# Placement of the deferred RMS-norm statistic inside the first wave of a streamed matmul phase

A Trainium2 kernel in Tile, reviewed for correctness before it was run.

## The reference

~~~python
import math
import jax, jax.numpy as jnp
from jax import lax
import numpy as np
D_MODEL = 2048
BATCH = 1
SEQ = 256
DEPTH = 1
N_META = 16
POOL_WINDOWS = (2, 4, 8, 16)
POOL_GROUP = 256
POOL_WIDTH = POOL_GROUP * len(POOL_WINDOWS)
MLA_HEADS = 16
Q_LORA = 512
KV_LORA = 512
QK_NOPE = 128
QK_ROPE = 64
V_DIM = 128
QK_DIM = QK_NOPE + QK_ROPE
MLA_WIDTH = MLA_HEADS * V_DIM
ROPE_THETA = 10000.0
SOFTMAX_SCALE = QK_DIM ** -0.5
D_FF = 5632
Q_BLOCK = 128
EPS = 1e-6
SPLITS = (POOL_WIDTH,
          POOL_WIDTH + Q_LORA,
          POOL_WIDTH + Q_LORA + KV_LORA,
          POOL_WIDTH + Q_LORA + KV_LORA + QK_ROPE,
          POOL_WIDTH + Q_LORA + KV_LORA + QK_ROPE + D_MODEL)
IN_COLS = POOL_WIDTH + Q_LORA + KV_LORA + QK_ROPE + 2 * D_MODEL
kernel_name = 'hybrid_pool_mla_macaron_block'
def _rmsnorm(x, gain):
    x32 = x.astype(jnp.float32)
    y = x32 * lax.rsqrt(jnp.mean(x32 * x32, axis=-1, keepdims=True) + EPS)
    return (y * gain.astype(jnp.float32)).astype(x.dtype)
def _swiglu(h, w_gu, w_down):
    g, u = jnp.split(h @ w_gu, 2, axis=-1)
    return (jax.nn.silu(g) * u) @ w_down
def _rope_tables(L, dtype):
    pos = jnp.arange(L, dtype=jnp.float32)
    inv = ROPE_THETA ** (-jnp.arange(0, QK_ROPE, 2, dtype=jnp.float32) / QK_ROPE)
    ang = pos[:, None] * inv[None, :]
    ang = jnp.concatenate([ang, ang], axis=-1)
    return jnp.cos(ang).astype(dtype), jnp.sin(ang).astype(dtype)
def _rotate(x, cos, sin):
    x1, x2 = jnp.split(x, 2, axis=-1)
    return x * cos + jnp.concatenate([-x2, x1], axis=-1) * sin
def _multiscale_pool(u, pool_w, pool_scale):
    B, L, _ = u.shape
    u32 = u.astype(jnp.float32)
    cs = jnp.concatenate([jnp.zeros_like(u32[:, :1]), jnp.cumsum(u32, axis=1)], axis=1)
    hi = jnp.arange(1, L + 1)
    outs = []
    for g, w in enumerate(POOL_WINDOWS):
        csg = cs[..., g * POOL_GROUP:(g + 1) * POOL_GROUP]
        lo = jnp.maximum(hi - w, 0)
        cnt = (hi - lo).astype(jnp.float32)[None, :, None]
        mean = (csg[:, hi] - csg[:, lo]) / cnt
        outs.append(mean - u32[..., g * POOL_GROUP:(g + 1) * POOL_GROUP])
    d = jnp.stack(outs, axis=2).astype(u.dtype)
    y = jnp.einsum('blgc,gcd->blgd', d, pool_w).reshape(B, L, POOL_WIDTH)
    return y * pool_scale
def _attend_block(q_blk, q_pos, k, v, k_pos):
    s = jnp.einsum('bqhd,bkhd->bhqk', q_blk, k, preferred_element_type=jnp.float32) * SOFTMAX_SCALE
    mask = k_pos[None, :] <= q_pos[:, None]
    s = jnp.where(mask[None, None], s, jnp.float32(-1e30))
    p = jax.nn.softmax(s, axis=-1).astype(v.dtype)
    return jnp.einsum('bhqk,bkhd->bqhd', p, v)
def _mla(c_q, c_kv, k_rope, q_a_norm, w_q_b, kv_a_norm, w_kv_b, cos, sin):
    B, L, _ = c_q.shape
    q = (_rmsnorm(c_q, q_a_norm) @ w_q_b).reshape(B, L, MLA_HEADS, QK_DIM)
    q_nope, q_pe = jnp.split(q, [QK_NOPE], axis=-1)
    q_pe = _rotate(q_pe, cos[:, None, :], sin[:, None, :])
    kv = (_rmsnorm(c_kv, kv_a_norm) @ w_kv_b).reshape(B, L, MLA_HEADS, QK_NOPE + V_DIM)
    k_nope, v = jnp.split(kv, [QK_NOPE], axis=-1)
    k_pe = _rotate(k_rope, cos, sin)
    q = jnp.concatenate([q_nope, q_pe], axis=-1)
    k = jnp.concatenate([k_nope, jnp.broadcast_to(k_pe[:, :, None, :], (B, L, MLA_HEADS, QK_ROPE))], axis=-1)
    pos = jnp.arange(L)
    o_meta = _attend_block(q[:, :N_META], pos[:N_META], k[:, :N_META], v[:, :N_META], pos[:N_META])
    n_blk = (L - N_META) // Q_BLOCK
    q_real = q[:, N_META:].reshape(B, n_blk, Q_BLOCK, MLA_HEADS, QK_DIM).transpose(1, 0, 2, 3, 4)
    pos_real = pos[N_META:].reshape(n_blk, Q_BLOCK)
    o_real = lax.map(lambda a: _attend_block(a[0], a[1], k, v, pos), (q_real, pos_real))
    o_real = o_real.transpose(1, 0, 2, 3, 4).reshape(B, L - N_META, MLA_HEADS, V_DIM)
    o = jnp.concatenate([o_meta, o_real], axis=1)
    return o.reshape(B, L, MLA_WIDTH)
def _hybrid_mixer(h, w_in, pool_w, pool_scale, w_pool_o, q_a_norm, w_q_b, kv_a_norm, w_kv_b,
                  w_mla_o, w_out, cos, sin):
    z = h @ w_in
    u_pool, c_q, c_kv, k_rope, g_pool, g_mla = jnp.split(z, SPLITS, axis=-1)
    y_pool = _multiscale_pool(u_pool, pool_w, pool_scale) @ w_pool_o
    y_mla = _mla(c_q, c_kv, k_rope, q_a_norm, w_q_b, kv_a_norm, w_kv_b, cos, sin) @ w_mla_o
    y = jax.nn.sigmoid(g_pool) * y_pool + jax.nn.sigmoid(g_mla) * y_mla
    return y @ w_out
def setup_inputs(seed: int = 0) -> dict:
    key = jax.random.key(seed)
    ks = jax.random.split(key, 32)
    def dense(k, shape, fan_in):
        return jax.random.normal(k, shape, jnp.float32) * (fan_in ** -0.5)
    def gain(k, shape):
        return 1.0 + 0.1 * jax.random.normal(k, shape, jnp.float32)
    return {
        'x': jax.random.normal(ks[0], (BATCH, SEQ, D_MODEL), jnp.float32),
        'meta_tokens': jax.random.normal(ks[1], (N_META, D_MODEL), jnp.float32),
        'norm_ffn1_pre': gain(ks[2], (DEPTH, D_MODEL)),
        'norm_ffn1_post': gain(ks[3], (DEPTH, D_MODEL)),
        'ffn1_w_gu': dense(ks[4], (DEPTH, D_MODEL, 2 * D_FF), D_MODEL),
        'ffn1_w_down': dense(ks[5], (DEPTH, D_FF, D_MODEL), D_FF),
        'norm_mix_pre': gain(ks[6], (DEPTH, D_MODEL)),
        'norm_mix_post': gain(ks[7], (DEPTH, D_MODEL)),
        'w_in': dense(ks[8], (DEPTH, D_MODEL, IN_COLS), D_MODEL),
        'pool_w': dense(ks[9], (DEPTH, len(POOL_WINDOWS), POOL_GROUP, POOL_GROUP), POOL_GROUP),
        'pool_scale': gain(ks[10], (DEPTH, POOL_WIDTH)),
        'w_pool_o': dense(ks[11], (DEPTH, POOL_WIDTH, D_MODEL), POOL_WIDTH),
        'q_a_norm': gain(ks[12], (DEPTH, Q_LORA)),
        'w_q_b': dense(ks[13], (DEPTH, Q_LORA, MLA_HEADS * QK_DIM), Q_LORA),
        'kv_a_norm': gain(ks[14], (DEPTH, KV_LORA)),
        'w_kv_b': dense(ks[15], (DEPTH, KV_LORA, MLA_HEADS * (QK_NOPE + V_DIM)), KV_LORA),
        'w_mla_o': dense(ks[16], (DEPTH, MLA_WIDTH, D_MODEL), MLA_WIDTH),
        'w_out': dense(ks[17], (DEPTH, D_MODEL, D_MODEL), D_MODEL),
        'norm_ffn2_pre': gain(ks[18], (DEPTH, D_MODEL)),
        'norm_ffn2_post': gain(ks[19], (DEPTH, D_MODEL)),
        'ffn2_w_gu': dense(ks[20], (DEPTH, D_MODEL, 2 * D_FF), D_MODEL),
        'ffn2_w_down': dense(ks[21], (DEPTH, D_FF, D_MODEL), D_FF),
    }
def reference(x, meta_tokens, norm_ffn1_pre, norm_ffn1_post, ffn1_w_gu, ffn1_w_down,
              norm_mix_pre, norm_mix_post, w_in, pool_w, pool_scale, w_pool_o,
              q_a_norm, w_q_b, kv_a_norm, w_kv_b, w_mla_o, w_out,
              norm_ffn2_pre, norm_ffn2_post, ffn2_w_gu, ffn2_w_down):
    B = x.shape[0]
    meta = jnp.broadcast_to(meta_tokens.astype(x.dtype)[None], (B, N_META, D_MODEL))
    h = jnp.concatenate([meta, x], axis=1)
    L = h.shape[1]
    cos, sin = _rope_tables(L, h.dtype)
    for i in range(DEPTH):
        h = h + 0.5 * _rmsnorm(_swiglu(_rmsnorm(h, norm_ffn1_pre[i]), ffn1_w_gu[i], ffn1_w_down[i]),
                               norm_ffn1_post[i])
        m = _hybrid_mixer(_rmsnorm(h, norm_mix_pre[i]), w_in[i], pool_w[i], pool_scale[i], w_pool_o[i],
                          q_a_norm[i], w_q_b[i], kv_a_norm[i], w_kv_b[i], w_mla_o[i], w_out[i], cos, sin)
        h = h + _rmsnorm(m, norm_mix_post[i])
        h = h + 0.5 * _rmsnorm(_swiglu(_rmsnorm(h, norm_ffn2_pre[i]), ffn2_w_gu[i], ffn2_w_down[i]),
                               norm_ffn2_post[i])
    return h[:, N_META:]
_drawn_inputs = setup_inputs
def setup_inputs(seed=0):
    import zlib
    import numpy as np
    out = dict(_drawn_inputs(seed))
    spreads = {}
    factors = {'q_a_norm': 4.507, 'kv_a_norm': 3.482, 'pool_scale': 3.089}
    for name, (base, spread) in spreads.items():
        noise = np.random.default_rng([zlib.crc32(name.encode()), seed]).standard_normal(out[name].shape)
        drawn = base * np.exp(spread * noise) if base else spread * noise
        out[name] = __import__('jax').numpy.asarray(drawn.astype(out[name].dtype))
    for name, factor in factors.items():
        out[name] = (out[name] * factor).astype(out[name].dtype)
    return out
~~~

## The kernel before

This version passed the check below.

~~~python
import math
from contextlib import ExitStack
import numpy as np
import concourse.bass as bass
import concourse.tile as tile
from concourse import mybir
F32 = mybir.dt.float32
F32R = mybir.dt.float32r
AF = mybir.ActivationFunctionType
ALU = mybir.AluOpType
P = 128
DM = 2048
NMETA = 16
L = 272
R = 256
KD = DM // P
DFF = 5632
KF = DFF // P
HEADS = 16
EPS = 1e-6
SCALE = 192.0 ** -0.5
WINDOWS = (2, 4, 8, 16)
CH, PT = 8, 4
RAW, HL = 4, 6
WARM = (3, 3)
GAP, SPACE, WAVE = 4, 12, 7
EARLY = 6
G_F1PRE, G_F1POST, G_MPRE, G_MPOST, G_F2PRE, G_F2POST = (16 * i for i in range(6))
G_PS, G_QA, G_KVA = 96, 104, 108
NG = 112
C_COS, C_SIN, C_MASK, C_KPE, C_FREE = 0, 272, 544, 960, 1232
SLOT = KD * L
class Nothing:
    def __getattr__(self, name):
        return self
    def __getitem__(self, key):
        return self
    def __call__(self, *args, **kwargs):
        return self
    def __enter__(self):
        return self
    def __exit__(self, *args):
        return False
class Weights:
    def __init__(self, nc, raw, parts, src, order, tick):
        self.nc, self.raw, self.parts, self.src, self.tick = nc, raw, parts, src, tick
        self.plan = order
        self.total = 0 if order is None else -(-len(order) // CH)
        self.order = []
        self.loaded, self.split = {}, {}
        self.n_loaded = self.n_split = self.n_low = 0
        self.most = 1 << 30
    def load(self, upto):
        while self.n_loaded < min(upto, self.total):
            c = self.n_loaded
            t = self.raw.tile([P, CH * P], F32, tag="raw", name=f"raw{c}")
            step = PT * P if c == 0 else CH * P
            for a in range(0, CH * P, step):
                self.nc.sync.dma_start(t[:, a : a + step], self.src[c, :, a : a + step])
            self.loaded[c] = t
            self.n_loaded += 1
    def divide(self, upto):
        nc = self.nc
        n = PT * P
        while self.n_split < min(upto, self.most, self.total * CH // PT):
            p = self.n_split
            c, half = divmod(p, CH // PT)
            t = self.loaded[c][:, half * n : (half + 1) * n]
            hi = self.parts.tile([P, n], F32R, tag="hi", name=f"hi{p}")
            lo = self.parts.tile([P, n], F32R, tag="lo", name=f"lo{p}")
            nc.scalar.activation(hi, t, AF.Copy)
            self.split[p] = (hi, lo, t)
            self.n_split += 1
            self.lower(p if p < EARLY else p - 1)
    def keep(self, on):
        self.most = len(self.order) // PT + HL if on else 1 << 30
    def lower(self, upto):
        while self.n_low <= upto:
            hi, lo, t = self.split[self.n_low]
            self.nc.vector.tensor_tensor(lo, t, hi.bitcast(F32), op=ALU.subtract)
            self.n_low += 1
    def take(self, *tiles):
        n = len(tiles)
        room = PT - len(self.order) % PT
        if room < n:
            self.order += [None] * room
        at = len(self.order)
        self.order += tiles
        if self.plan is None:
            return Nothing(), Nothing()
        assert self.plan[at : at + n] == list(tiles)
        p, j = divmod(at, PT)
        self.load((p + HL - 1) * PT // CH + RAW)
        self.divide(p + min(HL - 1, p // 2 + 2))
        self.lower(p)
        for _ in tiles:
            self.tick()
        hi, lo, _ = self.split[p]
        s = slice(j * P, (j + n) * P)
        return hi[:, s], lo[:, s]
class Later:
    def __init__(self):
        self.now, self.due = 0, []
    def __call__(self, *steps):
        at = self.now
        for delay, run in steps:
            at += delay
            self.due.append((at, run))
        self.due.sort(key=lambda d: d[0])
    def tick(self):
        self.now += 1
        while self.due and self.due[0][0] <= self.now:
            self.due.pop(0)[1]()
    def flush(self):
        while self.due:
            self.due.pop(0)[1]()
def build(nc, tc, ctx, hT, wsrc, gains_d, const_d, tables_d, out, order):
    mm = nc.tensor.matmul
    act = nc.scalar.activation
    dve = nc.vector
    pool_e = nc.gpsimd
    keep = ctx.enter_context(tc.tile_pool(name="keep", bufs=1))
    raw = ctx.enter_context(tc.tile_pool(name="raw", bufs=RAW))
    parts = ctx.enter_context(tc.tile_pool(name="parts", bufs=HL))
    big = ctx.enter_context(tc.tile_pool(name="big", bufs=9))
    tmp = ctx.enter_context(tc.tile_pool(name="tmp", bufs=6))
    psum = ctx.enter_context(tc.tile_pool(name="psum", bufs=8, space=bass.MemoryType.PSUM))
    later = Later()
    W = Weights(nc, raw, parts, wsrc, order, later.tick)
    def slot(cols, dt, name):
        t = big.tile([P, SLOT], dt, tag="S", name=name)
        return t[:, :cols]
    def slot3(n, m, dt, name):
        return slot(n * m, dt, name).rearrange("p (a b) -> p a b", a=n)
    def bank(name):
        return psum.tile([P, 512], F32, tag="ps", name=name)
    def temp(name):
        return tmp.tile([P, L], F32, tag="tmp", name=name)
    h = slot3(KD, L, F32, "h")
    gains = keep.tile([P, NG], F32, tag="gains", name="gains")
    const = keep.tile([P, 2 * P], F32, tag="const", name="const")
    nc.sync.dma_start(gains, gains_d)
    zero = temp("zero")
    dve.memset(zero, 0.0)
    act(zero[:, P : P + 1], zero[:, :1], AF.Copy)
    for a, n, c in ((0, 1, 1), (1, 1, 2), (2, 2, 4), (4, 4, RAW)):
        nc.sync.dma_start(h[:, a : a + n, :], hT[:, a : a + n, :])
        W.load(c)
    ident, ones = const[:, :P], const[:, P:]
    eps = keep.tile([P, 2], F32, tag="eps", name="eps")
    pool_e.memset(eps[:, 0:1], EPS)
    pool_e.memset(eps[:, 1:2], 4 * EPS)
    acc = keep.tile([P, L], F32, tag="acc", name="acc")
    rs = keep.tile([P, L], F32, tag="rs", name="rs")
    small = keep.tile([P, 16], F32, tag="small", name="small")
    att = keep.tile([P, 1024], F32R, tag="att", name="att")
    def gain(col, k):
        return gains[:, col + k : col + k + 1]
    class Two:
        def __init__(self, n, T, name, src=None):
            self.T, self.at = T, 16 * T
            self.s = src or [slot(self.at, F32R, f"{name}{i}") for i in range(-(-n // 8))]
            self.s = [a[:, : self.at].rearrange("p (a b c) -> p a b c", a=8, b=2) for a in self.s]
        def hi(self, k, t=None):
            return self.s[k // 8][:, k % 8, 0, self.T - (t or self.T) :]
        def lo(self, k, t=None):
            return self.s[k // 8][:, k % 8, 1, self.T - (t or self.T) :]
        def both(self, k, t):
            return self.s[k // 8][:, k % 8, :, self.T - t :]
    def mm3(o, w, x, first, last):
        (wh, wl), (xh, xl) = w, x
        mm(o, wh, xh, start=first, stop=False)
        mm(o, wh, xl, start=False, stop=False)
        mm(o, wl, xh, start=False, stop=last)
    def mm_wide(b, w, x, k, first, last):
        mm(b.rearrange("p (b c) -> p b c", b=2), w[0], x.both(k, R), start=first, stop=last,
           skip_group_check=True)
        mm(b[:, :R], w[1], x.hi(k, R), start=False, stop=last, skip_group_check=True)
    def join(b, s):
        act(s, b[:, R:], AF.Copy)
        return GAP, lambda: dve.tensor_tensor(s, b[:, :R], s, op=ALU.add)
    def warm(n, x=ident):
        b = bank("warm")
        for _ in range(n):
            mm(b[:, :P], x[:, :P], x[:, :P], start=True, stop=True)
    def rms_sums(sources, T, n, half=False):
        b = bank("rms")
        tt = (0, P, L - P)[: 3 if T == L else 2]
        m, c0 = len(tt), 400
        for i, s in enumerate(sources):
            for j, t0 in enumerate(tt):
                mm(b[:, c0 + j : c0 + j + 1], s[:, t0 : t0 + P], ones[:, :1],
                   start=i == 0 and j == 0, stop=i == len(sources) - 1, skip_group_check=True)
        sd = tmp.tile([P, 4], F32, tag="sd", name="sd", bufs=2)
        f = 4 if half else 1
        act(sd[:, :m], b[:, c0 : c0 + m], AF.Sqrt, scale=f / n, bias=eps[:, f // 4 : f // 4 + 1])
        dve.reciprocal(sd[:, :m], sd[:, :m])
        return b, sd
    def rms_spread(b, sd, T):
        for j, (t0, c) in enumerate(((0, 0), (P, 0), (L - P, P - NMETA))[: 3 if T == L else 2]):
            mm(b[:, t0 + c : t0 + P], sd[:, j : j + 1].to_broadcast([P, P]), ident[:, c:],
               start=True, stop=True)
    def rms(sources, T, n, half=False, wait=(0, 0)):
        b, sd = rms_sums(sources, T, n, half)
        warm(wait[0])
        rms_spread(b, sd, T)
        warm(wait[1])
        return b
    def squares(src, T, j, last=False, e=pool_e):
        if j == 0:
            act(acc[:, :T], src, AF.Square)
            return []
        s = temp("sq")
        act(s[:, :T], src, AF.Square)
        if last:
            return [s]
        e.tensor_tensor(acc[:, :T], acc[:, :T], s[:, :T], op=ALU.add)
        return []
    def load_table(func=AF.Sqrt):
        act(small[:, 15:16], eps[:, 0:1], func)
    class Stream:
        def __init__(self, T, g, update, first=None):
            self.T, self.g, self.update, self.first = T, g, update, first
            self.x = Two(KD, T, "x")
            self.late = 2 if first else 0
        def begin(self):
            (old, new, b, r), hi = self.first, self.x.hi(0)
            dve.tensor_tensor(new, new, b, op=ALU.mult)
            act(r, b, AF.Copy)
            dve.tensor_tensor(hi, old, new, op=ALU.add)
            dve.tensor_tensor(new, old, new, op=ALU.add)
            dve.tensor_tensor(self.x.lo(0), new, hi.bitcast(F32), op=ALU.subtract)
        def step(self, s):
            k, T = s + 1, self.T
            if k < 0 and self.first:
                self.begin()
                return
            todo = self.update(k + 1) if k + 1 < KD else ()
            split = 0 <= k < KD and not (k == 0 and self.first)
            if split:
                src, g, hi = h[:, k, L - T :], gain(self.g, k), self.x.hi(k)
                act(hi, src, AF.Copy, scale=g)
            for f in todo:
                f()
            if split:
                dve.scalar_tensor_tensor(self.x.lo(k), src, g, hi.bitcast(F32),
                                         op0=ALU.mult, op1=ALU.subtract)
            if self.late and k == self.late:
                for f in self.update(0):
                    f()
            if self.late <= k < KD:
                for j in range(0 if k == self.late else k, k + 1):
                    squares(h[:, j, L - T :], T, j, e=dve if self.first else pool_e)
        def scale(self):
            b, sd = rms_sums([acc], self.T, DM)
            def spread():
                rms_spread(b, sd, self.T)
                dve.tensor_copy(rs[:, : self.T], b[:, : self.T])
            return spread
    def products(names, n_k, x, T, wave, evac, stream=None, hooks={}, narrow=()):
        wide = [T == R and i not in narrow for i in range(len(names))]
        def part(i, k, b):
            t = T[i] if isinstance(T, list) else T
            w = W.take((names[i][0], k, names[i][1]))
            if wide[i]:
                mm_wide(b, w, x, k, k == 0, k == n_k - 1)
            else:
                mm3(b[:, :t], w, (x.hi(k, t), x.lo(k, t)), k == 0, k == n_k - 1)
        def two(i, k, b):
            w = [W.take((names[i][0], k + j, names[i][1])) for j in range(2)]
            for j, (wh, _) in enumerate(w):
                mm(b.rearrange("p (b c) -> p b c", b=2), wh, x.both(k + j, R), start=k + j == 0,
                   stop=k + j == n_k - 1, skip_group_check=True)
            for j, (_, wl) in enumerate(w):
                mm(b[:, :R], wl, x.hi(k + j, R), start=False, stop=k + j == n_k - 1, skip_group_check=True)
        def begin():
            todo = []
            W.keep(True)
            for i in range(wave):
                w, t = W.take((names[i][0], 0, names[i][1])), T[i] if isinstance(T, list) else T
                for wi in w:
                    mm(banks[i][:, :t], wi, x.hi(0, t), start=wi is w[0], stop=False, skip_group_check=wide[i])
                todo.append((w[0], t))
            for i, (wh, t) in enumerate(todo):
                c = R if wide[i] else 0
                mm(banks[i][:, c : c + t], wh, x.lo(0, t), start=False, stop=False, skip_group_check=wide[i])
            W.keep(False)
        banks = [bank(f"w{i}") for i in range(wave)]
        if stream:
            stream.step(-2)
            stream.step(-1)
            W.divide(1)
        for k in range(n_k if wave else 0):
            if stream:
                stream.step(k)
            if k in hooks:
                hooks[k]()
            if stream and stream.first and k == 0:
                begin()
                continue
            for i in range(wave):
                part(i, k, banks[i])
                if stream and k == n_k - 1 and i in (2, 5):
                    spread = stream.scale() if i == 2 else spread()
        for j in range(wave):
            i = (j - 1) % wave if wave % 2 else j
            later((1 + SPACE * j, lambda i=i: evac(i, banks[i], wide[i])))
        for i in range(wave, len(names)):
            b = bank("m")
            for k in range(0, n_k, 2):
                if wide[i]:
                    two(i, k, b)
                else:
                    part(i, k, b)
                    part(i, k + 1, b)
            evac(i, b, wide[i])
    def post(names, n_k, x, T, g_post, half, wait, g_pre, wave, spare=None):
        room = slot(SLOT, F32, "t")
        t = room[:, : KD * T].rearrange("p (a b) -> p a b", a=KD)
        r = room[:, KD * T : KD * T + T] if T == R else spare()
        last, first = [], []
        def evac(j, b, wide):
            def rest():
                last.extend(squares(s, T, j, j == KD - 1))
                act(t[:, j, :], s, AF.Copy, scale=gain(g_post, j))
                if j == KD - 3 and g_pre is not None:
                    for name, src in (("old", h[:, 0, L - T :]), ("new", t[:, 0, :])):
                        first.append(temp(name)[:, :T])
                        act(first[-1], src, AF.Copy, scale=gain(g_pre, 0))
            if wide:
                s = temp("sum")[:, :R]
                later(join(b, s), (GAP, rest))
            else:
                s = b[:, :T]
                rest()
        products(names, n_k, x, T, wave, evac, narrow=(KD - 1,))
        later.flush()
        b = rms([acc] + last, T, DM, half, wait)
        first += b[:, :T], r
        return t, r, first
    def advance(t, r, first, T, g_pre):
        def update(k):
            hk = h[:, k, L - T :]
            return (lambda: dve.tensor_tensor(t[:, k, :], t[:, k, :], r, op=ALU.mult),
                    lambda: dve.tensor_tensor(hk, hk, t[:, k, :], op=ALU.add))
        return Stream(T, g_pre, update, first)
    def ffn(x, w_gu, w_down, g_post, wait, g_pre, spare=None):
        T = x.T
        a = Two(KF, T, "a")
        names = [(w_gu, j // 2 + (KF if j % 2 else 0)) for j in range(2 * KF)]
        gate = {}
        def evac(i, b, wide):
            j = i // 2
            u = temp("gu")[:, :T]
            scale = lambda src: dve.tensor_tensor(u, src, rs[:, :T], op=ALU.mult)
            if wide:
                first = (join(b, u), (0, lambda: scale(u)))
            else:
                scale(b[:, :T])
                first = ()
            if i % 2 == 0:
                gate[j] = u
                later(*first, (GAP, lambda: act(u, u, AF.Silu)))
                return
            hi, lo = a.hi(j), a.lo(j)
            later(*first, (GAP, lambda: dve.tensor_tensor(u, u, gate.pop(j), op=ALU.mult)),
                  (GAP, lambda: act(hi, u, AF.Copy)),
                  (GAP, lambda: dve.tensor_tensor(lo, u, hi.bitcast(F32), op=ALU.subtract)))
        products(names, KD, x.x, T, WAVE if x.first else 6, evac, x)
        later.flush()
        load_table()
        return post([(w_down, j) for j in range(KD)], KF, a, T, g_post, True, wait, g_pre, 0, spare)
    warm(10, zero)
    def arrive(k):
        if k % 2 or not 4 <= k <= 10:
            return ()
        return (lambda: nc.scalar.dma_start(const, const_d) if k == 4 else None,
                lambda: pool_e.dma_start(h[:, k + 4 : k + 6, :], hT[:, k + 4 : k + 6, :]),)
    made = {}
    def spare():
        made["MA"] = slot(SLOT, F32, "MA")
        pool_e.dma_start(made["MA"][:, :C_KPE], tables_d)
        return made["MA"][:, SLOT - L :]
    after = ffn(Stream(L, G_F1PRE, arrive), "ffn1_w_gu", "ffn1_w_down", G_F1POST, WARM, G_MPRE, spare)
    x = advance(*after, L, G_MPRE)
    MA = made["MA"]
    cos, sin, mask = MA[:, C_COS:C_SIN], MA[:, C_SIN:C_MASK], MA[:, C_MASK:C_KPE]
    kpe = MA[:, C_KPE:C_FREE]
    ckv = MA[:, C_FREE : C_FREE + 4 * L].rearrange("p (a b) -> p a b", a=4)
    cq = MA[:, C_FREE + 4 * L : C_FREE + 4 * L + 4 * R].rearrange("p (a b) -> p a b", a=4)
    kr = MA[:, C_FREE + 4 * L + 4 * R : C_FREE + 5 * L + 4 * R]
    CB = slot(8 * L + 8 * R, F32R, "CB")
    ckvh, ckvl = (CB[:, i * 4 * L : (i + 1) * 4 * L] for i in range(2))
    cq2 = CB[:, 8 * L : 8 * L + 8 * R].rearrange("p (a b c) -> p a b c", a=4, b=2)
    U = slot(10 * L, F32, "U")
    u = U[:, : 8 * L].rearrange("p (a b) -> p a b", a=8)
    win = [U[:, (8 + i) * L : (9 + i) * L] for i in range(2)]
    D = Two(8, R, "D")
    def rotate(o, src, T):
        c = slice(L - T, L)
        r = temp("rot")
        def cross(q):
            a, z = 32 * q, 32 * (q ^ 1)
            pool_e.tensor_tensor(r[a : a + 32, :T], src[z : z + 32, :T], sin[z : z + 32, c], op=ALU.mult)
        later(*[(1, lambda q=q: cross(q)) for q in range(4)],
              (1, lambda: pool_e.tensor_tensor(o, src[:, :T], cos[:, c], op=ALU.mult)),
              (1, lambda: pool_e.tensor_tensor(o, o, r[:, :T], op=ALU.add)))
    def norm_small(src, T, g, hi, lo):
        st = {}
        def sums():
            st["b"], st["sd"] = rms_sums([acc], T, 512)
        def scale(j):
            dve.tensor_tensor(src[:, j, :], src[:, j, :], st["b"][:, :T], op=ALU.mult)
        def high(j):
            act(hi(j), src[:, j, :], AF.Copy, scale=gain(g, j))
        def low(j):
            dve.scalar_tensor_tensor(lo(j), src[:, j, :], gain(g, j), hi(j).bitcast(F32),
                                     op0=ALU.mult, op1=ALU.subtract)
        later(*[(2 if j else 0, lambda j=j: squares(src[:, j, :], T, j)) for j in range(4)])
        later((14, sums), (6, lambda: rms_spread(st["b"], st["sd"], T)), (3, lambda: scale(0)))
        for j in range(4):
            if j:
                later((23 + j, lambda j=j: scale(j)))
            later((27 + 3 * j, lambda j=j: high(j)), (4, lambda j=j: low(j)))
    def windows(j):
        w = WINDOWS[j // 2]
        s = u[:, j, :]
        n, i = 1, 0
        while n < w:
            o = win[i]
            pool_e.tensor_tensor(o[:, 2 * n - 1 : L], s[:, 2 * n - 1 : L], s[:, n - 1 : L - n], op=ALU.add)
            s, n, i = o, 2 * n, 1 - i
        d = temp("d")
        def mean():
            dve.scalar_tensor_tensor(d[:, :R], s[:, NMETA:], 1.0 / w, u[:, j, NMETA:],
                                     op0=ALU.mult, op1=ALU.subtract)
        def high():
            act(D.hi(j), d[:, :R], AF.Copy)
        def low():
            dve.tensor_tensor(D.lo(j), d[:, :R], D.hi(j).bitcast(F32), op=ALU.subtract)
        later((9, mean), (2, high), (2, low))
    names = [("w_in", ("kv", j)) for j in range(4)] + [("w_in", ("kr", 0))]
    names += [("w_in", ("q", j)) for j in range(4)] + [("w_in", ("u", j)) for j in range(8)]
    width = [L] * 5 + [R] * 4 + [L] * 8
    def evac_in(i, b, wide):
        T = width[i]
        to = ([ckv[:, j, :] for j in range(4)] + [kr] + [cq[:, j, :] for j in range(4)]
              + [u[:, j, :] for j in range(8)])[i]
        dve.tensor_tensor(to, b[:, :T], rs[:, L - T :], op=ALU.mult)
        if i == 5:
            rotate(kpe, kr, L)
        if i == 10:
            norm_small(ckv, L, G_KVA, lambda j: ckvh[:, j * L : (j + 1) * L],
                       lambda j: ckvl[:, j * L : (j + 1) * L])
        if i == 12:
            norm_small(cq, R, G_QA, lambda j: cq2[:, j, 0, :], lambda j: cq2[:, j, 1, :])
        if i >= 9:
            windows(i - 9)
    products(names, KD, x.x, width, WAVE, evac_in, x)
    zp_rest = slot(SLOT, F32, "zp")
    zp = zp_rest[:, : KD * R].rearrange("p (a b) -> p a b", a=KD)
    zp_rest = zp_rest[:, KD * R :]
    zm = slot3(KD, R, F32, "zm")
    names = [("w_in", ("gp" if i < KD else "gm", i % KD)) for i in range(2 * KD)]
    Y = {}
    def evac_gate(i, b, wide):
        z = (zp if i < KD else zm)[:, i % KD, :]
        later(join(b, z), (0, lambda: dve.tensor_tensor(z, z, rs[:, NMETA:], op=ALU.mult)),
              (GAP, lambda: act(z, z, AF.Sigmoid)))
        if i == 8:
            Y["all"] = slot(SLOT, F32R, "Y")
            Y["y"] = Two(8, R, "y", [Y["all"]])
        if 8 <= i < 16:
            g, m = divmod(i - 8, 2)
            c = bank("pool")
            for k in range(2):
                mm3(c[:, :R], W.take(("pool_w", (g, k), m)), (D.hi(2 * g + k), D.lo(2 * g + k)), k == 0, k == 1)
            j, s = i - 8, gain(G_PS, i - 8)
            hi, lo = Y["y"].hi(j), Y["y"].lo(j)
            act(hi, c[:, :R], AF.Copy, scale=s)
            later((2, lambda: dve.scalar_tensor_tensor(lo, c[:, :R], s, hi.bitcast(F32),
                                                       op0=ALU.mult, op1=ALU.subtract)))
        if i == 17:
            rest = Y["all"][:, 16 * R :]
            pool_e.memset(rest.bitcast(F32), 0.0)
            for part, e in ((0, pool_e), (1, dve)):
                src = CB[:, 4 * L * part : 4 * L * (part + 1)].rearrange("p (a b) -> p a b", a=4)
                dst = rest[:, 16 * part : 16 * part + P].rearrange("p (a b) -> p a b", a=4)
                later((4, lambda e=e, dst=dst, src=src: e.tensor_copy(
                    dst[:, :, :NMETA], src[:, :, L - NMETA :].bitcast(F32))))
    products(names, KD, x.x, R, 0, evac_gate)
    later.flush()
    load_table(AF.Exp)
    yp, tail = Y["y"], Y["all"][:, 16 * R :]
    O = [slot(SLOT, F32R, f"o{i}") for i in range(2)]
    o2 = Two(HEADS, R, "o", O)
    q_h, q_l = (t[:, 16 * R :] for t in O)
    VP = slot(SLOT, F32R, "VP")
    v_h, v_l = (VP[:, i * 1024 : (i + 1) * 1024].rearrange("p (a b) -> p a b", a=2) for i in range(2))
    pt = VP[:, 2048:3072].rearrange("p (a b) -> p a b", a=2)
    k_h, k_l, kr_h, kr_l = (VP[:, 3072 + i * L : 3072 + (i + 1) * L] for i in range(4))
    rest = VP[:, 3072 + 4 * L : 3072 + 4 * L + P]
    pool_e.memset(pt[:, :, :P].bitcast(F32), 0.0)
    qr2 = [att[:, i * R : (i + 1) * R] for i in range(2)]
    v_rest = att[:, 2 * R :]
    at = [C_FREE]
    def ring(n, cols):
        r = []
        for _ in range(n):
            r.append(MA[:, at[0] : at[0] + cols])
            at[0] += cols
        assert at[0] <= SLOT
        return r
    qp_r, p_r = ring(2, R), ring(2, 528)
    act(kr_h, kpe, AF.Copy)
    later((2, lambda: dve.tensor_tensor(kr_l, kpe, kr_h.bitcast(F32), op=ALU.subtract)))
    def in_parts(b, hi, lo, T):
        later((1, lambda: act(hi, b[:, :T], AF.Copy)),
              (2, lambda: dve.tensor_tensor(lo, b[:, :T], hi.bitcast(F32), op=ALU.subtract)))
    def proj_q(i):
        b = bank("q")
        for k in range(4):
            mm3(b[:, :R], W.take(("w_q_b", k, ("n", i))), (cq2[:, k, 0, :], cq2[:, k, 1, :]), k == 0, k == 3)
        in_parts(b, q_h, q_l, R)
    def proj_k(i):
        b = bank("k")
        for k in range(4):
            s = slice(k * L, (k + 1) * L)
            mm3(b[:, :L], W.take(("w_kv_b", k, ("k", i))), (ckvh[:, s], ckvl[:, s]), k == 0, k == 3)
        in_parts(b, k_h, k_l, L)
    def proj_qr(i):
        b = bank("qr")
        for k in range(4):
            mm3(b[:, :R], W.take(("w_q_b", k, ("r", i))), (cq2[:, k, 0, :], cq2[:, k, 1, :]), k == 0, k == 3)
        c = temp("qr")
        later((1, lambda: act(c[:, :R], b[:, :R], AF.Copy)), (0, lambda: rotate(qp_r[i % 2], c, R)))
    def parts_qr(i, wait):
        src = qp_r[i % 2]
        def high():
            for j, e in enumerate(qr2):
                a = 64 * j
                act(e[a : a + 64, :], src[a : a + 64, :], AF.Copy)
        def low(j):
            a, z, e = 64 * j, 64 - 64 * j, qr2[j]
            dve.tensor_tensor(e[z : z + 64, :], src[a : a + 64, :], e[a : a + 64, :].bitcast(F32),
                              op=ALU.subtract)
        later((wait, high), (3, lambda: low(0)), (0, lambda: low(1)))
    def proj_v(g):
        bs = [bank(f"v{i}") for i in range(3)]
        for k in range(4):
            wh, wl = W.take(*[("w_kv_b", k, ("v", 4 * g + j)) for j in range(4)])
            for part in range(2):
                h_, l_ = (CB[:, o : o + P] for o in (i * 4 * L + k * L + part * P for i in range(2)))
                mm(bs[part], h_, wh, start=k == 0, stop=False)
                mm(bs[part], h_, wl, start=False, stop=False)
                mm(bs[part], l_, wh, start=False, stop=k == 3)
            c = tail[:, 32 * k : 32 * k + P]
            mm(bs[2], c, wh, start=k == 0, stop=False)
            mm(bs[2], c, wl, start=False, stop=k == 3)
        def high(part):
            act(v_h[:, part, :], bs[part], AF.Copy)
        def low(part):
            dve.tensor_tensor(v_l[:, part, :], bs[part], v_h[:, part, :].bitcast(F32), op=ALU.subtract)
        def last():
            for a in (0, 64):
                act(v_rest[a : a + 32], bs[2][:32], AF.Copy)
        later((0, lambda: high(0)), (1, lambda: high(1)), (1, last), (0, lambda: low(0)), (1, lambda: low(1)),
              (1, lambda: dve.tensor_tensor(v_rest[32:64], bs[2][:32], v_rest[:32].bitcast(F32), op=ALU.subtract)))
    def scores(i):
        b = bank("s")
        e = qr2[i % 2]
        for c, t0, n in ((0, 0, 144), (144, P, L)):
            t = slice(t0, t0 + P)
            o, pairs = b[:, c : c + n], ((q_h, k_h), (q_h, k_l), (q_l, k_h), (e, kr_h), (e, kr_l))
            for j, (x, y) in enumerate(pairs):
                mm(o, x[:, t], y[:, :n], start=j == 0, stop=j == 4)
        p = p_r[i % 2]
        st = tmp.tile([P, 6], F32, tag="st", name="st", bufs=2)
        blocks = list(enumerate(((0, 144), (144, L))))
        def greatest():
            for j, (c, n) in blocks:
                dve.tensor_tensor_reduce(p[:, c : c + n], b[:, c : c + n], mask[:, c : c + n], scale=1.0,
                                         scalar=-3.0e38, op0=ALU.add, op1=ALU.max, accum_out=st[:, j : j + 1])
            dve.tensor_scalar_mul(st[:, 2:4], st[:, 0:2], -SCALE)
        def exponents():
            for j, (c, n) in blocks:
                act(p[:, c : c + n], p[:, c : c + n], AF.Exp, scale=SCALE, bias=st[:, 2 + j : 3 + j],
                    accum_out=st[:, 4 + j : 5 + j])
        def shares():
            dve.reciprocal(st[:, 4:6], st[:, 4:6])
            dve.tensor_scalar_mul(p[:, 416:512].rearrange("p (a b) -> p a b", a=6),
                                  p[:, None, 400:416].to_broadcast([P, 6, NMETA]), st[:, 5:6])
            dve.tensor_scalar_mul(p[:, 512:], p[:, P : P + NMETA], st[:, 4:5])
            dve.tensor_scalar_mul(p[:, :P], p[:, :P], st[:, 4:5])
            dve.tensor_scalar_mul(p[:, 144:400], p[:, 144:400], st[:, 5:6])
        later((2, greatest), (3, exponents), (2, shares))
    def turn(i):
        b = bank("pt")
        p = p_r[i % 2]
        for c, a, n in ((P, 272, P), (2 * P, 0, P), (3 * P, 144, P), (0, 416, 112)):
            nc.tensor.transpose(b[:n, c : c + P], p[:, a : a + n], ident)
        def high():
            act(pt[:, 0, P:], b[:, P:], AF.Copy)
            act(pt[:NMETA, 0, :P], b[96:112, :P], AF.Copy)
            act(rest[:96], b[:96, :P], AF.Copy)
        def low():
            for lo, src, hi in ((pt[:, 1, P:], b[:, P:], pt[:, 0, P:]),
                                (pt[:NMETA, 1, :P], b[96:112, :P], pt[:NMETA, 0, :P]),
                                (rest[64:96], b[64:96, :P], rest[64:96])):
                dve.tensor_tensor(lo, src, hi.bitcast(F32), op=ALU.subtract)
        later((1, high), (3, low))
    def values(i):
        b = bank("o")
        c = slice((i % 4) * P, (i % 4 + 1) * P)
        for part, s in ((0, slice(R, 2 * R)), (1, slice(0, R))):
            mm3(b[:, :R], (v_h[:, part, c], v_l[:, part, c]), (pt[:, 0, s], pt[:, 1, s]), part == 0, part == 1)
            if part == 0:
                mm(b[:, P:R], v_rest[:96, c], rest[:96], start=False, stop=False, skip_group_check=True)
        hi, lo = o2.hi(i), o2.lo(i)
        later((1, lambda: act(hi, b[:, :R], AF.Copy)),
              (2, lambda: dve.tensor_tensor(lo, b[:, :R], hi.bitcast(F32), op=ALU.subtract)))
    def pool_out(m, ks, b):
        for k in ks:
            mm3(b[:, :R], W.take(("w_pool_o", k, m)), (yp.hi(k), yp.lo(k)), k == 0, k == 7)
        if ks[-1] == 7:
            later((1, lambda: dve.tensor_tensor(zp[:, m, :], b[:, :R], zp[:, m, :], op=ALU.mult)))
    proj_qr(0)
    proj_q(0)
    proj_k(0)
    proj_v(0)
    parts_qr(0, 2)
    later.flush()
    for i in range(HEADS):
        scores(i)
        if i % 2 and i + 1 < HEADS:
            parts_qr(i // 2 + 1, 9)
        if i % 2 == 0 and i + 2 < HEADS:
            proj_qr(i // 2 + 1)
        if i + 1 < HEADS:
            proj_q(i + 1)
        if i:
            turn(i - 1)
        if i + 1 < HEADS:
            proj_k(i + 1)
        b = bank("po")
        pool_out(i, range(4), b)
        if i:
            values(i - 1)
        if i and i % 4 == 0:
            proj_v(i // 4)
        pool_out(i, range(4, 8), b)
    y = Two(KD, R, "y")
    def evac_mla(m, b, wide):
        z, s = zm[:, m, :], temp("sum")[:, :R]
        def gated():
            dve.tensor_tensor(z, s, z, op=ALU.mult)
            pool_e.tensor_tensor(z, z, zp[:, m, :], op=ALU.add)
        later(join(b, s), (0, gated), (GAP + 3, lambda: act(y.hi(m), z, AF.Copy)),
              (GAP, lambda: dve.tensor_tensor(y.lo(m), z, y.hi(m).bitcast(F32), op=ALU.subtract)))
    last = HEADS - 1
    products([("w_mla_o", m) for m in range(KD)], HEADS, o2, R, 2, evac_mla,
             hooks={3: lambda: turn(last), 8: lambda: values(last)})
    later.flush()
    load_table()
    after = post([("w_out", m) for m in range(KD)], KD, y, R, G_MPOST, False, WARM, G_F2PRE, 6)
    t, _, (b, r) = ffn(advance(*after, R, G_F2PRE), "ffn2_w_gu", "ffn2_w_down", G_F2POST, (0, 0), None)
    for a, n, e in ((0, 1, dve), (1, 1, dve), (3, 1, pool_e), (2, 1, dve), (4, 2, dve), (8, 1, pool_e), (6, 2, dve),
                    (9, 2, dve), (11, 1, pool_e), (12, 2, dve), (15, 1, pool_e), (14, 1, dve)):
        o, f = t[:, a : a + n, :], b if e is dve else r
        if n > 1:
            f = f[:, None, :].to_broadcast([P, n, R])
        else:
            f = f[:, None, :]
        e.tensor_tensor(o, o, f, op=ALU.mult)
        e.tensor_tensor(o, o, h[:, a : a + n, NMETA:], op=ALU.add)
        nc.sync.dma_start(out[:, a : a + n, :], o)
        if a == 0:
            act(r, b, AF.Copy)
    return W.order
def columns(name, m):
    a = np.arange(P)
    if name == "w_in":
        kind, j = m
        if kind == "kr":
            return 2048 + a % 64
        return {"u": 0, "q": 1024, "kv": 1536, "gp": 2112, "gm": 4160}[kind] + j * P + a
    if name == "w_q_b":
        kind, i = m
        if kind == "n":
            return i * 192 + a
        return (2 * i + a // 64) * 192 + P + a % 64
    if name == "w_kv_b":
        kind, i = m
        return i * 256 + (P if kind == "v" else 0) + a
    return m * P + a
def constants():
    f = np.float32
    pos = np.arange(L, dtype=f)
    inv = (f(10000.0) ** (-np.arange(0, 64, 2, dtype=f) / f(64))).astype(f)
    ang = (pos[:, None] * inv[None, :]).astype(f)
    cos, sin = np.cos(ang).T.astype(f), np.sin(ang).T.astype(f)
    mask = np.zeros((P, 416), f)
    q = np.arange(P)[:, None]
    mask[:, :144][np.arange(144)[None, :] > q + 16] = -1e30
    mask[:, 144:][np.arange(L)[None, :] > q + 144] = -1e30
    tables = np.concatenate([np.tile(cos, (4, 1)), np.tile(np.concatenate([sin, -sin]), (2, 1)), mask], 1)
    const = np.concatenate([np.eye(P, dtype=f), np.ones((P, P), f)], 1)
    return const, np.ascontiguousarray(tables)
def kernel(**inputs):
    import concourse.bacc as bacc
    from concourse.bass_utils import run_bass_kernel_spmd
    a = {k: np.asarray(v) for k, v in inputs.items()}
    dry = ExitStack()
    none = Nothing()
    order = build(none, none, dry, none, none, none, none, none, none, None)
    n = -(-len(order) // CH)
    w = np.zeros((n, P, CH, P), np.float32)
    for i, key in enumerate(order):
        if key is None:
            continue
        name, k, m = key
        src = a[name][0]
        if name == "pool_w":
            g, k = k
            src = src[g]
        c = columns(name, m)
        rows = src[k * P : (k + 1) * P]
        w[i // CH, :, i % CH, :] = rows[:, c[0] : c[0] + P] if c[-1] - c[0] == P - 1 and c[64] == c[0] + 64 else rows[:, c]
    hT = np.concatenate([a["meta_tokens"], a["x"][0]], 0).T.reshape(KD, P, L).transpose(1, 0, 2)
    gains = [a[k][0].reshape(-1, P).T for k in (
        "norm_ffn1_pre", "norm_ffn1_post", "norm_mix_pre", "norm_mix_post", "norm_ffn2_pre",
        "norm_ffn2_post", "pool_scale", "q_a_norm", "kv_a_norm")]
    const, tables = constants()
    arrays = {
        "hT": np.ascontiguousarray(hT), "w": w.reshape(n, P, CH * P),
        "gains": np.ascontiguousarray(np.concatenate(gains, 1)), "const": const, "tables": tables,
    }
    nc = bacc.Bacc("TRN2", target_bir_lowering=False, num_devices=1)
    args = [nc.dram_tensor(k, v.shape, F32, kind="ExternalInput").ap() for k, v in arrays.items()]
    out = nc.dram_tensor("out", (P, KD, R), F32, kind="ExternalOutput").ap()
    with tile.TileContext(nc) as tc, tc.manual_schedule(), ExitStack() as ctx:
        build(nc, tc, ctx, *args, out, order)
    r = run_bass_kernel_spmd(nc, [arrays], core_ids=[0])
    got = r.results[0]["out"]
    return np.ascontiguousarray(got.transpose(2, 1, 0)).reshape(1, R, DM)
~~~

## The change

Each streamed projection starts its matmuls on inputs not yet normalised and computes the per-token RMS factor alongside, applying it when the PSUM banks are evacuated. In the last K step of the first wave, the code issues the column sums of squares after one output group and the broadcast of the reciprocal root into `rs` three groups later. The change moves both points one group later, to groups 3 and 6. The accumulated squares then have more matmul time to finish before TensorE needs them.

~~~diff
--- before.py
+++ after.py
@@ -299,10 +299,10 @@
                 begin()
                 continue
             for i in range(wave):
                 part(i, k, banks[i])
-                if stream and k == n_k - 1 and i in (2, 5):
-                    spread = stream.scale() if i == 2 else spread()
+                if stream and k == n_k - 1 and i in (3, 6):
+                    spread = stream.scale() if i == 3 else spread()
         for j in range(wave):
             i = (j - 1) % wave if wave % 2 else j
             later((1 + SPACE * j, lambda i=i: evac(i, banks[i], wide[i])))
         for i in range(wave, len(names)):
~~~

## The check

The check is the build for the chip, then a run in the instruction-level simulator with its race detector on. The run must end, and the outputs must be finite and agree with the reference within bounds. The ways it can end:

A. it passes
B. a data race: two accesses to the same memory (SBUF, PSUM or DRAM) that nothing orders, a PSUM bank conflict among them
C. a semaphore race: a wait that different increments can meet, or an increment or clear that is not ordered with a wait and can change what the wait sees
D. deadlock or hang: instructions wait on each other for ever, whether the build finds the cycle, the simulator stops, or the run times out
E. NaN or inf turns up in an output or on the way
F. wrong values: finite, but they differ from the reference by more than the check allows
G. a read of memory that was never written or still holds another tile's data, or an access out of bounds
H. the build refuses the kernel: no space, an operand or instruction that the hardware rules do not allow, or a check of the builder such as low-precision accumulation
I. the chip stops the program with an error

## The review, before the run

**What the change moves.** `stream.scale()` does two things. It issues `rms_sums` at once, and it returns the closure `spread`. Only that closure writes `rs`, by `dve.tensor_copy(rs[:, : self.T], b[:, : self.T])`. Both calls sit inside `for i in range(wave):` and now fire at `i in (3, 6)`. The second needs `wave >= 7`.

**Wave size for each streamed caller.**
- Mixer: `products(names, KD, x.x, width, WAVE, evac_in, x)`, with `WAVE = 7`, so i runs 0..6 and both calls fire.
- ffn2: `WAVE if x.first else 6`. `advance(*after, R, G_F2PRE)` passes `first`, so the wave is 7 and both fire.
- ffn1: `Stream(L, G_F1PRE, arrive)` leaves `first=None`, so the wave is 6 and i runs 0..5. At k = 15, i = 3 assigns `spread = stream.scale()`. i = 6 never comes, so the closure is dropped. Under the old pair (2, 5), i = 5 was the last group of this wave and the call happened.

**Consequence in ffn1.** `rs` is allocated once by `rs = keep.tile([P, L], F32, tag="rs", name="rs")` and has no memset. Its only writer is the `tensor_copy` inside `spread`. ffn1 is the first phase, so no earlier phase left a value there.

The first evacuation, `later((1 + SPACE * j, ...evac...))` with j = 0, takes the narrow path because T = 272. It issues `scale(b[:, :T])`, that is `dve.tensor_tensor(u, src, rs[:, :T], op=ALU.mult)`. This reads all 272 columns of a tile with no write before it in program order. The first write comes only in the mixer phase.

Tile hands out a slot at the first write, so the read precedes even that. If the read reached the simulator, the bytes would hold the NaN fill and NaN would enter the gate values, then `a`, then `h`. No later write can repair ffn1. All 88 evacuations of the gate/up phase read the same unwritten tile.

**The dry pass does not catch it.** `build` with `Nothing` objects runs the same Python. `spread` is assigned at i = 3, and never calling it raises nothing. `W.take` is not involved, so the weight order and its assertion still match.

**Checked and safe.**
- `acc` is ready earlier than needed. The squares for k = 15 are issued at `step(14)`, before the last K step, and a later `rms_sums` only adds slack.
- PSUM banks: six wave banks plus one rms bank in ffn1 is 7 of 8. Seven plus one in the mixer and ffn2 is 8. The previous rms bank is last read in `begin()` by `act(r, b, AF.Copy)` and the multiply, so it is free long before k = 15.
- Mixer and ffn2 ordering: with an odd wave, group 6 is evacuated first, one tick after the loop. Its `rs` multiply is issued after the `tensor_copy` into `rs`, and Tile orders the two through the tile. The margin is thin but correct.
- The ffn1 rms bank and `sd` are written and read by the square root and reciprocal, then left unused. That blocks no slot.
- Unstreamed calls (`post`, the gates, `w_mla_o`) pass `stream=None`, so the changed condition is false for them.
- No manual semaphores are present, and weight DMAs and ring counts are unchanged.

**Least trusted place.** It is the literal `(3, 6)` against `WAVE if x.first else 6`. The remaining question is how the fault shows itself: as a refused read of an unwritten tile, or as NaN carried onward. The access itself is a read of memory never written.

Chances: A 1%, B 1%, C 1%, D 2%, E 27%, F 2%, G 60%, H 5%, I 1%.

Forecast: G

## The result

The version read memory that it had not written, or went out of bounds.

~~~text
RuntimeError: Attempt to read data for sbuf tensor rs_99 (id: 16) accessed memory that's uninitialized
~~~

## The repair

A later version passed the same check. Against the failing version:

~~~diff
--- before.py
+++ after.py
@@ -300,8 +300,8 @@
                 continue
             for i in range(wave):
                 part(i, k, banks[i])
-                if stream and k == n_k - 1 and i in (3, 6):
-                    spread = stream.scale() if i == 3 else spread()
+                if stream and k == n_k - 1 and i in (wave - 4, wave - 1):
+                    spread = stream.scale() if i == wave - 4 else spread()
         for j in range(wave):
             i = (j - 1) % wave if wave % 2 else j
             later((1 + SPACE * j, lambda i=i: evac(i, banks[i], wide[i])))
~~~

## Why

The fault is the literal pair in `if stream and k == n_k - 1 and i in (3, 6):` inside `for i in range(wave):`. The first index obtains a closure from `stream.scale()` and the second index calls it. The second call happens only if i reaches 6, so it needs a wave of at least 7.

The mixer passes `WAVE`, which is 7. ffn2 is also given 7, through `WAVE if x.first else 6`, because its stream carries `first`. ffn1 builds `Stream(L, G_F1PRE, arrive)`, whose `first` is None, so its wave is 6 and i runs 0 to 5.

At k = 15 and i = 3, ffn1 therefore issues `rms_sums`, the square root and the reciprocal. The returned closure is then left in the local name `spread` and never called. No Python error follows, and the weight order is unaffected because `W.take` is not involved.

That closure holds the only write of `rs` in the kernel: `dve.tensor_copy(rs[:, : self.T], b[:, : self.T])`. The tile comes from `keep.tile([P, L], F32, tag="rs", name="rs")` and is never cleared. ffn1 is the first phase, so no earlier phase filled it.

With an even wave, the first deferred evacuation is group 0. In ffn1 T is 272, so `wide` is false and `scale(b[:, :T])` runs at once, reading `rs[:, :T]`. There are 2 * 44 = 88 gate and up groups, and each of their evacuations reads the same tile. The first write of `rs` in code order comes only in the mixer. The message names `rs_99` and uninitialized memory, which matches the name given to this tile.

The repair tests `i in (wave - 4, wave - 1)` and selects `stream.scale()` at `wave - 4`. For a wave of 6 that is (2, 5), exactly the placement of the version that passed. For a wave of 7 it is (3, 6), the placement the change wanted. The last index is always the last trip of the loop, so the closure is called in every streamed phase before that phase's evacuations.

This cures the fault: `rs` is written with the right statistic before it is read, rather than filled with a placeholder. Both changed lines are needed, since condition and selector must agree. Nothing else differs between the failing version and the repaired one.

The message does not name the reading instruction, so the identification of group 0's multiply comes from code order. No timing is shown, so whether later placement gains anything in the mixer and ffn2 is not settled.

## On a chip

It would do harm on a chip too: by the code, ffn1 would multiply its gate and up results by whatever bytes lay at `rs`, and its own RMS factor would not be applied. What those bytes would hold is not shown, but nothing in the kernel puts the right values there before the read.

## The review in hindsight

The review was right on cause and letter. The deciding step was listing the wave of each streamed caller and finding that in ffn1 "i = 6 never comes, so the closure is dropped", then checking that `rs` has one writer and no memset. That turned a shifted index into a read with no write before it.

It left 27% on NaN carried onward and called the form of the failure the remaining question. The run settled it: the read itself was refused. The hedge cost nothing in the reasoning, since the review already stated that the access is a read of memory never written.

Its safe findings on `acc` and on the mixer and ffn2 ordering agree with the repair, which keeps (3, 6) for those two phases and passes.

## What to carry to other kernels

When a change moves a literal loop index that triggers work, evaluate the loop bound for every caller, including a conditional one such as `WAVE if x.first else 6`, and check that the index is still reached. Where a step returns a closure to be called later, find every path on which the call can be skipped and what only that closure writes. With a tile that has one writer and no initial fill, a skipped call becomes a read of unwritten memory, or of an earlier phase's values if an earlier call wrote the tile. Tying the trigger to the end of the loop, as `wave - 1` does, keeps it reached when the bound changes, but an earlier index tied the same way, such as `wave - 4`, still needs a bound of at least 4, so check the smallest bound any caller passes.
